# A change to a kernel

A Trainium2 kernel in Tile. Each change is traced through the code before it is run; then its result is given, and at the end why.

## The reference

~~~python
import jax, jax.numpy as jnp
from jax import lax
import numpy as np
D_MODEL = 1024
BATCH = 1
SEQ = 256
DEPTH = 2
N_META = 16
BLOCK = 128
N_PAD = BLOCK - N_META
FOX_HEADS = 8
FOX_HEAD_DIM = D_MODEL // 16
FOX_WIDTH = FOX_HEADS * FOX_HEAD_DIM
GLA_HEADS = 4
GLA_WIDTH = D_MODEL // 2
GLA_DV = GLA_WIDTH // GLA_HEADS
GLA_DK = GLA_DV // 2
GLA_KWIDTH = GLA_HEADS * GLA_DK
GLA_GATE_RANK = 16
GLA_GATE_TEMP = 16.0
D_FF = ((8 * D_MODEL // 3 + 127) // 128) * 128
RMS_EPS = 1e-6
SPLIT_SIZES = (FOX_WIDTH, FOX_WIDTH, FOX_WIDTH, FOX_HEADS, GLA_KWIDTH, GLA_KWIDTH, GLA_WIDTH, GLA_GATE_RANK, GLA_WIDTH, D_MODEL, D_MODEL)
N_IN = 3 * FOX_WIDTH + FOX_HEADS + 2 * GLA_KWIDTH + 2 * GLA_WIDTH + GLA_GATE_RANK + 2 * D_MODEL
kernel_name = "hybrid_fox_gla_macaron_meta"
def rmsnorm(x, gain):
    xf = x.astype(jnp.float32)
    y = xf * lax.rsqrt(jnp.mean(xf * xf, axis=-1, keepdims=True) + RMS_EPS)
    return (y * gain.astype(jnp.float32)).astype(x.dtype)
def swiglu(h, w_gu, w_down):
    gate, up = jnp.split(h @ w_gu, 2, axis=-1)
    return (jax.nn.silu(gate) * up) @ w_down
def to_heads(t, n_heads):
    b, l, _ = t.shape
    return t.reshape(b, l, n_heads, -1).transpose(0, 2, 1, 3)
def from_heads(t):
    b, h, l, d = t.shape
    return t.transpose(0, 2, 1, 3).reshape(b, l, h * d)
def fox_attention(q, k, v, log_f, key_valid):
    lp = q.shape[2]
    cum = jnp.cumsum(log_f, axis=-1)
    scale = FOX_HEAD_DIM ** -0.5
    outs = []
    for start in range(0, lp, BLOCK):
        end = start + BLOCK
        s = jnp.einsum('bhqd,bhkd->bhqk', q[:, :, start:end], k[:, :, :end]).astype(jnp.float32) * scale
        s = s + cum[:, :, start:end, None] - cum[:, :, None, :end]
        qpos = jnp.arange(start, end)[:, None]
        kpos = jnp.arange(end)[None, :]
        allowed = (kpos <= qpos) & (key_valid[None, :end] | (kpos == qpos))
        p = jax.nn.softmax(jnp.where(allowed, s, -jnp.inf), axis=-1)
        outs.append(jnp.einsum('bhqk,bhkd->bhqd', p.astype(v.dtype), v[:, :, :end]))
    return jnp.concatenate(outs, axis=2)
def gla_chunked(q, k, v, log_a):
    b, h, lp, dk = q.shape
    dv = v.shape[-1]
    n = lp // BLOCK
    def to_chunks(t):
        return jnp.moveaxis(t.reshape(b, h, n, BLOCK, t.shape[-1]), 2, 0)
    causal = jnp.tril(jnp.ones((BLOCK, BLOCK), dtype=bool))[:, :, None]
    def step(state, inp):
        qi, ki, vi, ai = inp
        cb = jnp.cumsum(ai, axis=2)
        qf, kf, vf = qi.astype(jnp.float32), ki.astype(jnp.float32), vi.astype(jnp.float32)
        inter = jnp.einsum('bhtk,bhkv->bhtv', qf * jnp.exp(cb), state)
        diff = cb[:, :, :, None, :] - cb[:, :, None, :, :]
        decay = jnp.exp(jnp.where(causal, diff, -jnp.inf))
        att = jnp.einsum('bhtk,bhsk,bhtsk->bhts', qf, kf, decay)
        intra = jnp.einsum('bhts,bhsv->bhtv', att, vf)
        last = cb[:, :, -1:, :]
        new_state = jnp.exp(last[:, :, 0, :, None]) * state + jnp.einsum('bhsk,bhsv->bhkv', kf * jnp.exp(last - cb), vf)
        return new_state, (inter + intra).astype(vi.dtype)
    s0 = jnp.zeros((b, h, dk, dv), jnp.float32)
    _, o = lax.scan(step, s0, (to_chunks(q), to_chunks(k), to_chunks(v), to_chunks(log_a)))
    return jnp.moveaxis(o, 0, 2).reshape(b, h, lp, dv)
def token_mixer(h, key_valid, w_in, w_alpha_up, b_alpha, b_f, g_gla_out, w_fox_o, w_gla_o, w_out):
    valid = key_valid.astype(jnp.float32)[None, :, None]
    points = np.cumsum(SPLIT_SIZES)[:-1].tolist()
    fq, fk, fv, ff, gq, gk, gv, ga, gr, g_merge_a, g_merge_b = jnp.split(h @ w_in, points, axis=-1)
    log_f = jax.nn.log_sigmoid(ff.astype(jnp.float32) + b_f.astype(jnp.float32)) * valid
    o_fox = fox_attention(to_heads(fq, FOX_HEADS), to_heads(fk, FOX_HEADS), to_heads(fv, FOX_HEADS),
                          log_f.transpose(0, 2, 1), key_valid)
    log_a = jax.nn.log_sigmoid((ga @ w_alpha_up).astype(jnp.float32) + b_alpha.astype(jnp.float32)) * (valid / GLA_GATE_TEMP)
    gk = gk * valid.astype(gk.dtype)
    o_gla = gla_chunked(to_heads(gq * (GLA_DK ** -0.5), GLA_HEADS), to_heads(gk, GLA_HEADS),
                        to_heads(gv, GLA_HEADS), to_heads(log_a, GLA_HEADS))
    o_gla = rmsnorm(o_gla, g_gla_out.reshape(GLA_HEADS, 1, GLA_DV))
    o_gla = from_heads(o_gla) * jax.nn.silu(gr)
    y = jax.nn.sigmoid(g_merge_a) * (from_heads(o_fox) @ w_fox_o) + jax.nn.sigmoid(g_merge_b) * (o_gla @ w_gla_o)
    return y @ w_out
def setup_inputs(seed: int = 0) -> dict:
    key = jax.random.key(seed)
    ks = jax.random.split(key, 21)
    def nrm(k, shape, scale):
        return jax.random.normal(k, shape, jnp.float32) * scale
    def gain(k):
        return 1.0 + nrm(k, (DEPTH, D_MODEL), 0.02)
    return {
        "x": nrm(ks[0], (BATCH, SEQ, D_MODEL), 1.0),
        "meta_tokens": nrm(ks[1], (N_META, D_MODEL), 1.0),
        "w_in": nrm(ks[2], (DEPTH, D_MODEL, N_IN), D_MODEL ** -0.5),
        "w_alpha_up": nrm(ks[3], (DEPTH, GLA_GATE_RANK, GLA_KWIDTH), GLA_GATE_RANK ** -0.5),
        "b_alpha": nrm(ks[4], (DEPTH, GLA_KWIDTH), 0.1),
        "b_f": 2.0 + nrm(ks[5], (DEPTH, FOX_HEADS), 0.1),
        "g_gla_out": 1.0 + nrm(ks[6], (DEPTH, GLA_WIDTH), 0.02),
        "w_fox_o": nrm(ks[7], (DEPTH, FOX_WIDTH, D_MODEL), FOX_WIDTH ** -0.5),
        "w_gla_o": nrm(ks[8], (DEPTH, GLA_WIDTH, D_MODEL), GLA_WIDTH ** -0.5),
        "w_out": nrm(ks[9], (DEPTH, D_MODEL, D_MODEL), D_MODEL ** -0.5),
        "w_ffn1_gu": nrm(ks[10], (DEPTH, D_MODEL, 2 * D_FF), D_MODEL ** -0.5),
        "w_ffn1_down": nrm(ks[11], (DEPTH, D_FF, D_MODEL), D_FF ** -0.5),
        "w_ffn2_gu": nrm(ks[12], (DEPTH, D_MODEL, 2 * D_FF), D_MODEL ** -0.5),
        "w_ffn2_down": nrm(ks[13], (DEPTH, D_FF, D_MODEL), D_FF ** -0.5),
        "g_pre_ffn1": gain(ks[14]),
        "g_post_ffn1": gain(ks[15]),
        "g_pre_mix": gain(ks[16]),
        "g_post_mix": gain(ks[17]),
        "g_pre_ffn2": gain(ks[18]),
        "g_post_ffn2": gain(ks[19]),
    }
def reference(x, meta_tokens, w_in, w_alpha_up, b_alpha, b_f, g_gla_out, w_fox_o, w_gla_o, w_out,
              w_ffn1_gu, w_ffn1_down, w_ffn2_gu, w_ffn2_down,
              g_pre_ffn1, g_post_ffn1, g_pre_mix, g_post_mix, g_pre_ffn2, g_post_ffn2):
    b = x.shape[0]
    pad = jnp.zeros((b, N_PAD, D_MODEL), x.dtype)
    meta = jnp.broadcast_to(meta_tokens.astype(x.dtype)[None], (b, N_META, D_MODEL))
    h = jnp.concatenate([pad, meta, x], axis=1)
    key_valid = jnp.arange(h.shape[1]) >= N_PAD
    for l in range(DEPTH):
        h = h + 0.5 * rmsnorm(swiglu(rmsnorm(h, g_pre_ffn1[l]), w_ffn1_gu[l], w_ffn1_down[l]), g_post_ffn1[l])
        mix = token_mixer(rmsnorm(h, g_pre_mix[l]), key_valid, w_in[l], w_alpha_up[l], b_alpha[l], b_f[l],
                          g_gla_out[l], w_fox_o[l], w_gla_o[l], w_out[l])
        h = h + rmsnorm(mix, g_post_mix[l])
        h = h + 0.5 * rmsnorm(swiglu(rmsnorm(h, g_pre_ffn2[l]), w_ffn2_gu[l], w_ffn2_down[l]), g_post_ffn2[l])
    return h[:, BLOCK:]
_drawn_inputs = setup_inputs
def setup_inputs(seed=0):
    import zlib
    import numpy as np
    out = dict(_drawn_inputs(seed))
    spreads = {}
    factors = {'g_gla_out': 3.001, 'g_pre_ffn2': 3.949, 'g_post_ffn2': 5.633, 'b_f': 25.488}
    for name, (base, spread) in spreads.items():
        noise = np.random.default_rng([zlib.crc32(name.encode()), seed]).standard_normal(out[name].shape)
        drawn = base * np.exp(spread * noise) if base else spread * noise
        out[name] = __import__('jax').numpy.asarray(drawn.astype(out[name].dtype))
    for name, factor in factors.items():
        out[name] = (out[name] * factor).astype(out[name].dtype)
    return out
~~~

## The kernel

This version passes the check below. Parts that the changes do not touch are left out, as marked.

~~~python
from contextlib import ExitStack
import numpy as np
import concourse.bass as bass
import concourse.tile as tile
from concourse import mybir
from concourse._compat import with_exitstack
F32 = mybir.dt.float32
F32R = mybir.dt.float32r
I32 = mybir.dt.int32
AF = mybir.ActivationFunctionType
ALU = mybir.AluOpType
AX = mybir.AxisListType
P = 128
META = 16
SEQ = 256
NT = META + SEQ
D = 1024
KC = D // P
FH, FD = 8, 64
GH, GDK, GDV = 4, 64, 128
EPS = 1e-6
NEG = -1e30
LEVELS = (64, 32, 16, 8, 4, 2, 1)
WT, WS = 1024, 512
W_BUFS, S_BUFS = 4, 10
V_PRE1, V_POST1, V_PREM, V_POSTM, V_PRE2, V_POST2 = 0, 8, 16, 24, 32, 40
V_GLA, V_BA, V_BF, NV = 48, 52, 54, 55
C_ID, C_ONE, C_MASK, C_LVL = 0, 128, 130, 402
C_SEL = C_LVL + 128 * (len(LEVELS) + 1)
C_NH = C_SEL + 8
NC = C_NH + 4
B_SM, B_GK, B_GQ, B_FK, B_FQ, B_FV, B_GV, B_GR, B_MA, B_MB, NB_IN = 0, 1, 3, 5, 9, 13, 17, 21, 25, 33, 41
TILES = ((0, 16), (16, 128), (144, 128))
@with_exitstack
def hybrid_kernel(ctx: ExitStack, tc: tile.TileContext, xT, w_in, w_al, w_fg, w_o, w_gu1, w_dn1, w_gu2, w_dn2, vecs, consts, out):
    nc = tc.nc
    depth = w_in.shape[0]
    NJ = w_gu1.shape[1] // 2
    cp = ctx.enter_context(tc.tile_pool(name="cp", bufs=1))
    wp = ctx.enter_context(tc.tile_pool(name="wp", bufs=4))
    sp = ctx.enter_context(tc.tile_pool(name="sp", bufs=2))
    ps = ctx.enter_context(tc.tile_pool(name="ps", bufs=2, space=bass.MemoryType.PSUM))
    BANKS = {"mm": 2, "pp": 2, "s": 3, "po": 1}
    def bank(tag):
        return ps.tile([P, 512], F32, tag=tag, name=tag, bufs=BANKS[tag])
    vec = cp.tile([P, depth, NV], F32, name="vec")
    nc.sync.dma_start(vec, vecs)
    h = cp.tile([P, KC, NT], F32, name="h")
    con = cp.tile([P, NC], F32, name="con")
    ident = con[:, C_ID : C_ID + P]
    one = con[:, C_ONE : C_ONE + 1]
    cmask = con[:, C_MASK : C_MASK + NT]
    nhalf = con[:, C_NH : C_NH + 4]
    ones = cp.tile([P, P], F32, name="ones")
    nc.gpsimd.memset(ones, 1.0)
    def follows(later, earlier, why):
        tc.add_manual_dep(later.ins, earlier.ins.name,
                          mybir.DependencyInfo(mybir.DependencyClass.NoSync, mybir.DependencyReason.DATA), reason=why)
    loaded = []
    def fetch(src, n=WT):
        w = wp.tile([P, WT], F32, tag="w", name="w", bufs=W_BUFS)
        nc.sync.dma_start(w[:, :n], src)
        return w
    def load_w(src, n=WT):
        return loaded.pop(0) if loaded else fetch(src, n)
    for i in range(4):
        nc.sync.dma_start(h[:, 2 * i : 2 * i + 2, :], xT[:, 2 * i : 2 * i + 2, :])
        loaded.append(fetch(w_gu1[0, i]))
    nc.scalar.dma_start(con, consts)
    held = []
    def split(w, a, b):
        n = b - a
        wh = wp.tile([P, WS], F32R, tag="wh", name="wh", bufs=S_BUFS)
        wl = wp.tile([P, WS], F32R, tag="wl", name="wl", bufs=S_BUFS)
        i = nc.scalar.copy(wh[:, :n], w[:, a:b])
        if held:
            held[1] += 1
            if held[1] >= S_BUFS:
                follows(i, held[0], "the operands of the products under way come first")
                held.clear()
        nc.vector.tensor_tensor(wl[:, :n], w[:, a:b], wh[:, :n].bitcast(F32), ALU.subtract)
        return wh, wl
    def mm3(o, w, col, x, start, stop):
        a, b = w[0][:, col : col + P], w[1][:, col : col + P]
        nc.tensor.matmul(o, a, x[0], start=start, stop=False)
        nc.tensor.matmul(o, a, x[1], start=False, stop=False)
        nc.tensor.matmul(o, b, x[0], start=False, stop=stop)
    def run(items, nk):
        def go(w, n):
            at = 0
            for a in range(0, n, WS):
                b = min(n, a + WS)
                s = split(w, a, b)
                for col in range(0, b - a, P):
                    o, x, k = items[at]
                    mm3(o, s, col, x, k == 0, k == nk - 1)
                    at += 1
        return go
    def block(src, o, xh, xl, c0):
        run([(o, (xh[:, c, c0:], xl[:, c, c0:]), c) for c in range(KC)], KC)(load_w(src), WT)
    def group(srcs, outs, xh, xl, c0):
        for i, src in enumerate(srcs):
            items = [(o, (xh[:, c, c0:], xl[:, c, c0:]), c) for c in (2 * i, 2 * i + 1) for o in outs]
            run(items, KC)(load_w(src), WT)
    def inv_rms(parts, n, factor):
        J = -(-n // P)
        while n % J:
            J += 1
        m = n // J
        st = bank("po")
        for i, part in enumerate(parts):
            for j in range(J):
                nc.tensor.matmul(st[:m, j : j + 1], part[:, j * m : (j + 1) * m], one, start=i == 0 and j == 0,
                                 stop=i == len(parts) - 1, skip_group_check=True)
        r = sp.tile([P, 4], F32, tag="r", name="r")
        rp = sp.tile([P, 4], F32, tag="rp", name="rp")
        dg = sp.tile([P, NT], F32, tag="dg", name="dg", bufs=1)
        q = 1.0 / (factor * factor)
        nc.vector.tensor_scalar(r[:m, :J], st[:m, :J], q / D, q * EPS, ALU.mult, ALU.add)
        nc.gpsimd.tensor_tensor(rp[:m, :J], r[:m, :J], nhalf[:m, :J], ALU.pow)
        d = dg[:m, :n].rearrange("p (j t) -> p j t", j=J)
        nc.vector.tensor_tensor(d, ident[:m, :m].unsqueeze(1).broadcast_to([m, J, m]),
                                rp[:m, :J].unsqueeze(2).broadcast_to([m, J, m]), ALU.mult)
        bc = bank("po")
        nc.tensor.matmul(bc[:, :n], ones[:m, :], dg[:m, :n], start=True, stop=True)
        return bc[:, :n]
    def prep(l, gcol, c0, yg=None, rb=None):
        n = NT - c0
        xh = cp.tile([P, KC, NT], F32R, tag="xh", name="xh")
        xl = cp.tile([P, KC, NT], F32R, tag="xl", name="xl")
        for c in range(KC):
            hc = h[:, c, c0:]
            if yg is not None:
                t = sp.tile([P, NT], F32, tag="t", name="t")
# ... lines 135 to 142 left out
        for c in range(KC):
            sq = sp.tile([P, NT], F32, tag="sq", name="sq", bufs=3)
# ... lines 145 to 149 left out
        rs = sp.tile([P, NT], F32, tag="rs", name="rs", bufs=1)
        nc.scalar.copy(rs[:, c0:], bc)
        return xh, xl, rs
    class Post:
        def __init__(self, l, gcol, n):
            self.l, self.g, self.n = l, gcol, n
            self.yg = cp.tile([P, KC, NT], F32, tag="yg", name="yg")
            self.acc = None
        def gain(self, m, o):
            nc.vector.tensor_scalar(self.yg[:, m, : self.n], o, vec[:, self.l, self.g + m : self.g + m + 1], None, ALU.mult)
        def add(self, m, o):
            n = self.n
            sq = sp.tile([P, NT], F32, tag="sq", name="sq", bufs=3)
            nc.scalar.activation(sq[:, :n], o, AF.Square)
            if m == KC - 1:
                self.parts, self.last = [self.acc, sq], o
                return
            self.gain(m, o)
            if m:
                nc.vector.tensor_tensor(sq[:, :n], self.acc[:, :n], sq[:, :n], ALU.add)
            self.acc = sq
        def done(self, factor):
            rb = inv_rms(self.parts, self.n, factor)
            self.gain(KC - 1, self.last)
            return self.yg, rb
    PAIRS = (("mm", "mm"), ("pp", "pp"), ("s", "s"))
    def ffn(l, w_gu, w_dn, xh, xl, rs, gcol, c0):
        n = NT - c0
        with tc.tile_pool(name="ffn", bufs=2) as fp:
            hh = fp.tile([P, NJ, NT], F32R, tag="hh", name="hh", bufs=1)
            hl = fp.tile([P, NJ, NT], F32R, tag="hl", name="hl", bufs=1)
            def act(j, pg, pu):
                tg = fp.tile([P, NT], F32, tag="tg", name="tg")
                nc.vector.tensor_tensor(tg[:, :n], pg, rs[:, c0:], ALU.mult)
                sg = fp.tile([P, NT], F32, tag="sg", name="sg")
                nc.scalar.activation(sg[:, :n], tg[:, :n], AF.Silu)
                tu = fp.tile([P, NT], F32, tag="tu", name="tu")
                nc.vector.tensor_tensor(tu[:, :n], pu, rs[:, c0:], ALU.mult)
                hd = fp.tile([P, NT], F32, tag="hd", name="hd")
                nc.vector.tensor_tensor(hd[:, :n], sg[:, :n], tu[:, :n], ALU.mult)
                nc.scalar.copy(hh[:, j, :n], hd[:, :n])
                nc.vector.tensor_tensor(hl[:, j, :n], hd[:, :n], hh[:, j, :n].bitcast(F32), ALU.subtract)
            o4 = [bank(t)[:, :n] for t in ("mm", "mm", "pp", "pp")]
            group([w_gu[l, i] for i in range(4)], o4, xh, xl, c0)
            act(0, o4[0], o4[2])
            act(1, o4[1], o4[3])
            for j in range(2, NJ):
                o2 = [bank(t)[:, :n] for t in PAIRS[j % 3]]
                for i in range(2):
                    block(w_gu[l, 2 * j + i], o2[i], xh, xl, c0)
                act(j, *o2)
            post = Post(l, gcol, n)
            for m in range(KC):
                o = bank("mm" if m % 2 else "pp")[:, :n]
                for k0 in range(0, NJ, 8):
                    k1 = min(NJ, k0 + 8)
                    w = load_w(w_dn[l, m, :, k0 * P : k1 * P], (k1 - k0) * P)
                    run([(o, (hh[:, k, :n], hl[:, k, :n]), k) for k in range(k0, k1)], NJ)(w, (k1 - k0) * P)
                post.add(m, o)
            return post.done(0.5)
    qa = cp.tile([104, FH, NT], F32, name="qa")
    ka = cp.tile([104, FH, NT], F32, name="ka")
    att = cp.tile([P, 2, 4, P], F32, name="att")
    att0 = cp.tile([META, 2, 2, META], F32, name="att0")
    nc.gpsimd.memset(qa[64:104], 0.0)
    nc.gpsimd.memset(ka[64:104], 0.0)
    nc.gpsimd.memset(att, 0.0)
    nc.gpsimd.memset(att0, 0.0)
    def head_marks():
        nc.scalar.copy(qa[64:72], con[64:72, C_SEL : C_SEL + 8].unsqueeze(2).broadcast_to([8, FH, NT]))
        nc.scalar.copy(ka[96:104], con[96:104, C_SEL : C_SEL + 8].unsqueeze(2).broadcast_to([8, FH, NT]))
    def mixer(l, xh, xl, rs, c0):
        n = NT - c0
        exps, late = [], []
        def act_exp(o, i, **k):
            exps.append(nc.scalar.activation(o, i, AF.Exp, **k))
        with tc.tile_pool(name="mix", bufs=1) as mp, tc.tile_pool(name="tmp", bufs=2) as tp:
            wal = mp.tile([16, GH * GDK], F32, name="wal")
            nc.sync.dma_start(wal, w_al[l])
            def scratch(shape, name):
                t = tp.tile([P, 832], F32, tag="p", name=name)
                k = int(np.prod(shape))
                t = t[:, :k]
                return t.rearrange("p (a b) -> p a b", a=shape[0]) if len(shape) == 2 else t
            first = ["s", "s", "s"]
            def block_of(b, c):
                o = bank(first.pop() if first else "mm")[:, : NT - c]
                block(w_in[l, b], o, xh, xl, c)
                return o
            o4 = [bank(t)[:, :NT] for t in ("mm", "mm", "pp", "pp")]
            group([w_in[l, i] for i in range(4)], o4, xh, xl, 0)
            sm = mp.tile([40, NT], F32, name="sm")
            gk = mp.tile([P, 2, NT], F32, name="gk")
            gq = mp.tile([P, 2, NT], F32, name="gq")
            G = mp.tile([P, 2, NT], F32, name="G")
            nc.vector.tensor_tensor(sm[0:16], o4[0][0:16], rs[0:16], ALU.mult)
            nc.vector.tensor_tensor(sm[32:40], o4[0][32:40], rs[32:40], ALU.mult)
            nc.vector.tensor_tensor(gk[:, 0, :], o4[1], rs, ALU.mult)
            nc.vector.tensor_tensor(gk[:, 1, :], o4[2], rs, ALU.mult)
            nc.vector.scalar_tensor_tensor(gq[:, 0, :], o4[3], GDK**-0.5, rs, ALU.mult, ALU.mult)
            def decays():
                a, b = scratch((3, NT), "lsa"), scratch((3, NT), "lsb")
                zs = [(sm[32:40], slice(32, 40), 2, V_BF)]
                for f in range(2):
                    z = bank("po")[:, :NT]
                    nc.tensor.matmul(z, wal[:, f * P : (f + 1) * P], sm[0:16], start=True, stop=True)
                    zs.append((z, slice(0, P), f, V_BA + f))
                for z, rows, f, col in zs:
                    bias = vec[rows, l, col : col + 1]
                    nc.scalar.activation(a[rows, f, :], z, AF.Abs, bias=bias)
                    nc.vector.tensor_scalar(b[rows, f, :], z, bias, 0.0, ALU.add, ALU.min)
                parts = ((slice(32, 40), 2, 3), (slice(0, P), 0, 2))
                for rows, f0, f1 in parts:
                    nc.scalar.activation(a[rows, f0:f1, :], a[rows, f0:f1, :], AF.Exp, scale=-1.0)
                for rows, f0, f1 in parts:
                    nc.scalar.activation(a[rows, f0:f1, :], a[rows, f0:f1, :], AF.Ln, bias=1.0)
                for rows, f0, f1 in parts:
                    nc.vector.tensor_tensor(b[rows, f0:f1, :], b[rows, f0:f1, :], a[rows, f0:f1, :], ALU.subtract)
                cf = a[32:40, 2, :]
                nc.vector.tensor_tensor_scan(cf, one[32:40].broadcast_to([8, NT]), b[32:40, 2, :], 0.0, ALU.mult, ALU.add)
                for f in range(2):
                    nc.vector.tensor_tensor_scan(G[:, f, :], one.broadcast_to([P, NT]), b[:, f, :], 0.0, ALU.mult, ALU.add)
                if l == 0:
                    head_marks()
                rep = cf.unsqueeze(1).broadcast_to([8, FH, NT])
                nc.scalar.copy(qa[96:104], rep)
                nc.scalar.activation(ka[64:72], rep, AF.Copy, scale=-1.0)
            def gq1():
                o = block_of(B_GQ + 1, 0)
                nc.vector.scalar_tensor_tensor(gq[:, 1, :], o, GDK**-0.5, rs, ALU.mult, ALU.mult)
            def heads(dst, b, i, scale):
                o = block_of(b, 0)
                for j in range(2):
                    s = slice(64 * j, 64 * j + 64)
                    if scale is None:
                        nc.vector.tensor_tensor(dst[0:64, 2 * i + j, :], o[s], rs[s], ALU.mult)
                    else:
                        nc.vector.scalar_tensor_tensor(dst[0:64, 2 * i + j, :], o[s], scale, rs[s], ALU.mult, ALU.mult)
            fv = [mp.tile([P, 512], F32, name=f"fv{i}") for i in range(2)]
            fvm = mp.tile([2 * META, 4, P], F32, name="fvm")
            vm = mp.tile([P, 2 * META], F32, name="vm")
            nc.gpsimd.memset(vm, 0.0)
            gv = [mp.tile([m, 512], F32, name=f"gv{i}") for i, (_, m) in enumerate(TILES)]
            vts = {}
            def values(b, i):
                o = block_of(b, 0)
                vt = tp.tile([P, NT], F32, tag="vt", name="vt")
                nc.vector.tensor_tensor(vt, o, rs, ALU.mult)
                vts[b] = vt
            def turn_fox(i):
                vt = vts.pop(B_FV + i)
                for j in range(2):
                    s = slice(64 * j, 64 * j + 64)
                    nc.scalar.copy(vm[s, META * j : META * (j + 1)], vt[s, 0:META])
                t = bank("s")
                for k in range(2):
                    nc.tensor.transpose(t[:, k * P : (k + 1) * P], vt[:, 16 + k * P : 16 + (k + 1) * P], ident)
                nc.tensor.transpose(t[: 2 * META, 2 * P : 3 * P], vm, ident)
                for k in range(2):
                    nc.scalar.copy(fv[k][:, i * P : (i + 1) * P], t[:, k * P : (k + 1) * P])
                nc.scalar.copy(fvm[:, i, :], t[: 2 * META, 2 * P : 3 * P])
            def turn_gla(i):
                vt = vts.pop(B_GV + i)
                t = bank("s")
                for k, (o, m) in enumerate(TILES):
                    nc.tensor.transpose(t[:m, k * P : (k + 1) * P], vt[:, o : o + m], ident)
                for k, (o, m) in enumerate(TILES):
                    nc.scalar.copy(gv[k][:, i * P : (i + 1) * P], t[:m, k * P : (k + 1) * P])
            gr = mp.tile([P, 4, NT], F32, name="gr")
            ag = cp.tile([P, KC, NT], F32, tag="yg", name="ag")
            bg = mp.tile([P, KC, NT], F32, name="bg")
            def sigmoid(o, i):
                late.append(nc.scalar.activation(o, i, AF.Sigmoid))
            def gate(dst, b, i):
                o = block_of(b, c0)
                nc.vector.tensor_tensor(dst[:, i, :n], o, rs[:, c0:], ALU.mult)
                if dst is gr:
                    sg = tp.tile([P, NT], F32, tag="sg", name="sg")
                    sigmoid(sg[:, :n], gr[:, i, :n])
                    nc.vector.scalar_tensor_tensor(gr[:, i, :n], gr[:, i, :n], vec[:, l, V_GLA + i : V_GLA + i + 1],
                                                   sg[:, :n], ALU.mult, ALU.mult)
                else:
                    sigmoid(dst[:, i, :n], dst[:, i, :n])
            def head_rows(x, hd):
                return x[64 * (hd % 2) : 64 * (hd % 2) + 64, hd // 2]
            def second(x, L):
                return x.rearrange("p (b u l) -> p b u l", u=2, l=L)[:, :, 1, :]
            Es = {}
            def level(i):
                L = LEVELS[i]
                o = 0 if 2 * L <= META else META
                E = tp.tile([P, 2, NT], F32, tag="E", name="E")
                Es[i] = E
                def halves(x):
                    if o == 0:
                        v = x.rearrange("p f (b u l) -> p (f b) u l", u=2, l=L)
                        return v[:, :, 0, :], v[:, :, 1, :]
                    v = x[:, :, o:].rearrange("p f (b u l) -> p f b u l", u=2, l=L)
                    return v[:, :, :, 0, :], v[:, :, :, 1, :]
# ... lines 349 to 356 left out
            def products(i):
                L = LEVELS[i]
                E = Es.pop(i)
# ... lines 360 to 373 left out
                for r in range(2):
                    for o, m, w, nq, c in ((att, P, P, 4, 0), (att0, META, META, 2, 256)):
# ... lines 376 to 381 left out
                        nc.vector.copy_predicated(dst, msk, src)
            def diagonal():
                pp = [bank("pp") for r in range(2)]
                p0 = [bank("s") for r in range(2)] if not c0 else None
# ... lines 386 to 402 left out
            am = mp.tile([META, 2, 4, P], F32, name="am")
            abc = mp.tile([P, 2, 2, P], F32, name="abc")
            ex = None
            def between_decays():
                nonlocal ex
                ex = scratch((2, 416), "ex")
# ... lines 409 to 417 left out
                nc.vector.tensor_tensor(ex[:, :, 272:416], ex[:, :, 272:416], gk[:, :, 0:144], ALU.mult)
            def between():
                pm, pb = [bank("pp") for r in range(2)], [bank("s") for r in range(2)]
                for hd in range(GH):
# ... lines 422 to 431 left out
            ofh = mp.tile([P, 4, NT], F32R, name="ofh")
            ofl = mp.tile([P, 4, NT], F32R, name="ofl")
            soft, turned = {}, {}
            SEGS = ((16, 144, 0), (144, 272, 144))
            def scores(b):
                p = scratch((2, 416), "p")
                mn = tp.tile([P, 4], F32, tag="mn", name="mn")
                s4 = tp.tile([P, 4], F32, tag="s4", name="s4")
# ... lines 440 to 454 left out
                pk = tp.tile([P, 2, 2, META], F32, tag="pk", name="pk")
                nc.scalar.copy(pk, p[:, :, 0:288].rearrange("p r (k x) -> p k r x", k=2)[:, :, :, :META])
                soft[b] = p, pk
            def turn_scores(b):
                p, pk = soft.pop(b)
                pt = tp.tile([P, 2, 384], F32, tag="pt", name="pt")
                ptm = tp.tile([2 * META, SEQ], F32, tag="ptm", name="ptm")
# ... lines 462 to 472 left out
            def weigh(b):
                pt, ptm = turned.pop(b)
                o = bank("po")
                nc.tensor.matmul(o[:, :SEQ], fvm[:, b, :], ptm, start=True, stop=False)
                for r in range(2):
                    s = slice(64 * r, 64 * r + 64)
                    v = slice(b * P + 64 * r, b * P + 64 * r + 64)
                    nc.tensor.matmul(o[s, :SEQ], fv[0][:, v], pt[:, r, 0:256], start=False, stop=False)
                    nc.tensor.matmul(o[s, P:SEQ], fv[1][:, v], pt[:, r, 256:384], start=False, stop=True)
                d = slice(META - c0, n)
                nc.scalar.copy(ofh[:, b, d], o[:, :SEQ])
                nc.vector.tensor_tensor(ofl[:, b, d], o[:, :SEQ], ofh[:, b, d].bitcast(F32), ALU.subtract)
            pm = mp.tile([META, FH, META], F32, name="pm")
            def meta_scores():
# ... lines 487 to 491 left out
                mx = tp.tile([META, FH], F32, tag="mmx", name="mmx")
                sums = tp.tile([META, FH], F32, tag="msm", name="msm")
                def every(x):
                    return x.unsqueeze(2).broadcast_to([META, FH, META])
# ... lines 496 to 501 left out
            def meta_weigh():
                t = bank("s")
                for b in range(4):
                    nc.tensor.transpose(t[: 2 * META, b * META : (b + 1) * META], pm[:, 2 * b : 2 * b + 2, :].rearrange("p a b -> p (a b)"), ident[:META, :META])
                pmT = tp.tile([2 * META, 4 * META], F32, tag="pmT", name="pmT", bufs=1)
                nc.scalar.copy(pmT, t[: 2 * META, : 4 * META])
                o = bank("s")
                for b in range(4):
                    nc.tensor.matmul(o[:, b * META : (b + 1) * META], fvm[:, b, :], pmT[:, b * META : (b + 1) * META], start=True, stop=True)
                o = o[:, : 4 * META].rearrange("p (b q) -> p b q", b=4)
                nc.scalar.copy(ofh[:, :, :META], o)
                nc.vector.tensor_tensor(ofl[:, :, :META], o, ofh[:, :, :META].bitcast(F32), ALU.subtract)
            ogh = mp.tile([P, 4, NT], F32R, name="ogh")
            ogl = mp.tile([P, 4, NT], F32R, name="ogl")
            normed = {}
            def heads_view(t):
                return t.rearrange("p a b -> p (a b)")[:, : GH * P].rearrange("p (h t) -> p h t", h=GH)
            def gla_values(k):
# ... lines 520 to 528 left out
                ss = tp.tile([P, 4], F32, tag="ss", name="ss")
                for hd in range(GH):
                    jk = tp.tile([P, P], F32, tag="jk", name="jk")
                    nc.scalar.activation(jk[:m], o[:, hd, :], AF.Square, accum_out=ss[:m, hd : hd + 1])
                nc.vector.tensor_scalar(ss[:m], ss[:m], 1.0 / GDV, EPS, ALU.mult, ALU.add)
                nc.gpsimd.tensor_tensor(ss[:m], ss[:m], nhalf[:m], ALU.pow)
                on = heads_view(tp.tile([P, 2, NT], F32, tag="E", name="on"))
                nc.vector.tensor_tensor(on[:m], o, ss[:m].unsqueeze(2).broadcast_to([m, GH, P]), ALU.mult)
                normed[k] = on
            def gla_gate(k):
                o, m = TILES[k]
                on = normed.pop(k)
                t = bank("s").rearrange("p (h t) -> p h t", h=GH)[:, :, :m]
                for hd in range(GH):
                    nc.tensor.transpose(t[:, hd, :], on[:m, hd, :], ident[:m, :m])
                og = heads_view(tp.tile([P, 2, NT], F32, tag="E", name="og"))
                d = slice(o - c0, o - c0 + m)
                nc.vector.tensor_tensor(og[:, :, :m], t, gr[:, :, d], ALU.mult)
                nc.scalar.copy(ogh[:, :, d], og[:, :, :m])
                nc.vector.tensor_tensor(ogl[:, :, d], og[:, :, :m], ogh[:, :, d].bitcast(F32), ALU.subtract)
            proj = [(gq1,)]
            for i in range(4):
                proj += [(heads, ka, B_FK + i, i, None), (heads, qa, B_FQ + i, i, FD**-0.5), (values, B_FV + i, i)]
            proj += [(values, B_GV + i, i) for i in range(4)]
            proj += [(gate, gr, B_GR + i, i) for i in range(4)]
            for i in range(KC):
                proj += [(gate, ag, B_MA + i, i), (gate, bg, B_MB + i, i)]
            extra = {}
            def at(i, f, *a):
                extra.setdefault(i, []).append((f, *a))
            at(1, decays)
            for b in range(4):
                at(5 + 3 * b, turn_fox, b)
                at(5 + 3 * b, scores, b)
                at(6 + 3 * b, turn_scores, b)
                at(7 + 3 * b, weigh, b)
            for i in range(len(LEVELS)):
                at(4 + 2 * i, level, i)
                at(5 + 2 * i, products, i)
            at(3, diagonal)
            if not c0:
                at(13, meta_scores)
                at(16, meta_weigh)
            at(17, between_decays)
            at(19, between)
            for i in range(4):
                at(15 + i, turn_gla, i)
            ks = (1, 2) if c0 else (0, 1, 2)
            for i, k in enumerate(ks):
                at(21 + 2 * i, gla_values, k)
                at(23 + 2 * i, gla_gate, k)
            for i, (f, *a) in enumerate(proj):
                for g, *b in extra.pop(i, ()):
                    g(*b)
                f(*a)
            assert not extra
            yh = cp.tile([P, KC, NT], F32R, tag="xh", name="yh")
            yl = cp.tile([P, KC, NT], F32R, tag="xl", name="yl")
            for m in range(KC):
                o2 = [bank(t)[:, :n] for t in PAIRS[m % 3]]
                items = [(o, (x[0][:, k, :n], x[1][:, k, :n]), k) for o, x in zip(o2, ((ofh, ofl), (ogh, ogl))) for k in range(4)]
                run(items, 4)(load_w(w_fg[l, m]), WT)
                nc.vector.tensor_tensor(ag[:, m, :n], ag[:, m, :n], o2[0], ALU.mult)
                nc.vector.tensor_tensor(bg[:, m, :n], bg[:, m, :n], o2[1], ALU.mult)
                nc.vector.tensor_tensor(ag[:, m, :n], ag[:, m, :n], bg[:, m, :n], ALU.add)
                nc.scalar.copy(yh[:, m, :n], ag[:, m, :n])
                nc.vector.tensor_tensor(yl[:, m, :n], ag[:, m, :n], yh[:, m, :n].bitcast(F32), ALU.subtract)
            for a in late:
                follows(a, exps[-1], "one change of the activation table")
            post = Post(l, V_POSTM, n)
            for m0, tags in ((0, ("mm", "mm", "pp", "pp")), (4, ("s", "s", "s", "mm"))):
                o4 = [bank(t)[:, :n] for t in tags]
                group([w_o[l, m0 + i] for i in range(4)], o4, yh[:, :, :n], yl[:, :, :n], 0)
                for i, o in enumerate(o4):
                    post.add(m0 + i, o)
            return post.done(1.0)
    yg = rb = None
    for l in range(depth):
        c0 = META if l == depth - 1 else 0
        x = prep(l, V_PRE1, 0, yg, rb)
        yg, rb = ffn(l, w_gu1, w_dn1, *x, V_POST1, 0)
        x = prep(l, V_PREM, 0, yg, rb)
        yg, rb = mixer(l, *x, c0)
        x = prep(l, V_PRE2, c0, yg, rb)
        yg, rb = ffn(l, w_gu2, w_dn2, *x, V_POST2, c0)
    n = SEQ
    for c in range(KC):
        y = yg[:, c, :n]
        nc.vector.tensor_tensor(y, y, rb, ALU.mult)
        eng = nc.gpsimd if c in (1, 4) else nc.vector
        eng.tensor_tensor(y, y, h[:, c, META:], ALU.add)
        q = nc.sync if c % 2 else nc.scalar
        q.dma_start(out[:, c, :], y)
def blocks(w):
    k, m = w.shape
    return np.ascontiguousarray(w.reshape(k // P, P, m // P, P).transpose(2, 1, 0, 3)).reshape(m // P, P, k)
def grouped(b, first):
    g = b[list(first)].reshape(4, P, 4, 2, P).transpose(2, 1, 3, 0, 4).reshape(4, P, WT)
    return np.concatenate([g, np.delete(b, list(first), axis=0)])
def gu_blocks(w):
    b = blocks(w)
    nj = b.shape[0] // 2
    rest = np.stack([b[:nj], b[nj:]], axis=1)[2:].reshape(-1, P, WT)
    return np.concatenate([b[[0, 1, nj, nj + 1]], rest])
def in_blocks(w):
    sizes = (512, 512, 512, 8, 256, 256, 512, 16, 512, 1024, 1024)
    at = np.concatenate([[0], np.cumsum(sizes)])
    fq, fk, fv, ff, gq, gk, gv, ga, gr, ma, mb = (w[:, a:b] for a, b in zip(at[:-1], at[1:]))
    small = np.zeros((w.shape[0], P), w.dtype)
    small[:, 0:16] = ga
    small[:, 32:40] = ff
    return blocks(np.concatenate([small, gk, gq, fk, fq, fv, gv, gr, ma, mb], axis=1))
def constants():
    c = np.zeros((P, NC), np.float32)
    c[:, C_ID : C_ID + P] = np.eye(P)
    c[:, C_ONE : C_ONE + 2] = 1.0
    i, k = np.arange(P)[:, None], np.arange(NT)[None, :]
    c[:, C_MASK : C_MASK + NT] = np.where(k <= 144 + i, 0.0, NEG)
    s, t = np.arange(P)[:, None], np.arange(P)[None, :]
    for n, L in enumerate(LEVELS):
        c[:, C_LVL + n * P : C_LVL + (n + 1) * P] = (s // (2 * L) == t // (2 * L)) & (s % (2 * L) < L) & (t % (2 * L) >= L)
    n = len(LEVELS)
    c[:, C_LVL + n * P : C_LVL + (n + 1) * P] = np.eye(P)
    c[64:72, C_SEL : C_SEL + 8] = np.eye(8)
    c[96:104, C_SEL : C_SEL + 8] = np.eye(8)
    c[:, C_NH : C_NH + 4] = -0.5
    return c
def pack(x, meta_tokens, w_in, w_alpha_up, b_alpha, b_f, g_gla_out, w_fox_o, w_gla_o, w_out, w_ffn1_gu, w_ffn1_down,
         w_ffn2_gu, w_ffn2_down, g_pre_ffn1, g_post_ffn1, g_pre_mix, g_post_mix, g_pre_ffn2, g_post_ffn2):
    depth = w_in.shape[0]
    seq = np.concatenate([meta_tokens, x[0]], axis=0)
    xT = np.ascontiguousarray(seq.reshape(NT, KC, P).transpose(2, 1, 0))
    vecs = np.zeros((P, depth, NV), np.float32)
    for col, g in ((V_PRE1, g_pre_ffn1), (V_POST1, g_post_ffn1), (V_PREM, g_pre_mix), (V_POSTM, g_post_mix),
                   (V_PRE2, g_pre_ffn2), (V_POST2, g_post_ffn2), (V_GLA, g_gla_out), (V_BA, b_alpha)):
        vecs[:, :, col : col + g.shape[1] // P] = g.reshape(depth, -1, P).transpose(2, 0, 1)
    vecs[32:40, :, V_BF] = b_f.T
    def each(f, *ws):
        return np.stack([f(*(w[l] for w in ws)) for l in range(depth)])
    return {
        "xT": xT,
        "w_in": each(lambda w: grouped(in_blocks(w), range(4)), w_in),
        "w_al": np.ascontiguousarray(w_alpha_up),
        "w_fg": each(lambda a, b: np.concatenate([blocks(a), blocks(b)], axis=2), w_fox_o, w_gla_o),
        "w_o": each(lambda w: np.concatenate([grouped(b, range(4)) for b in np.split(blocks(w), 2)]), w_out),
        "w_gu1": each(lambda w: grouped(gu_blocks(w), range(4)), w_ffn1_gu),
        "w_dn1": each(blocks, w_ffn1_down),
        "w_gu2": each(lambda w: grouped(gu_blocks(w), range(4)), w_ffn2_gu),
        "w_dn2": each(blocks, w_ffn2_down),
        "vecs": vecs,
        "consts": constants(),
    }
def kernel(**inputs):
    import concourse.bacc as bacc
    from concourse.bass_utils import run_bass_kernel_spmd
    arrays = pack(**{k: np.asarray(v) for k, v in inputs.items()})
    nc = bacc.Bacc("TRN2", target_bir_lowering=False, num_devices=1)
    args = [nc.dram_tensor(f"in_{k}", a.shape, mybir.dt.from_np(a.dtype), kind="ExternalInput").ap() for k, a in arrays.items()]
    args.append(nc.dram_tensor("out_0", (P, KC, SEQ), F32, kind="ExternalOutput").ap())
    with tile.TileContext(nc) as tc:
        hybrid_kernel(tc, *args)
    r = run_bass_kernel_spmd(nc, [{f"in_{k}": a for k, a in arrays.items()}], core_ids=[0])
    y = r.results[0]["out_0"]
    return np.ascontiguousarray(y.transpose(2, 1, 0)).reshape(1, SEQ, D)
~~~

## The check

Each version is built for the chip and then run in the instruction-level simulator with its race detector on. The run must end, and the outputs must be finite and agree with the reference within bounds. A version can fail by a data race, a semaphore race, a deadlock, NaN or inf, wrong values, a read of memory that it has not written, or a refusal by the build. The simulator fills memory that was never written with NaN and refuses most reads of bytes that still belong to an earlier tile. Tile gives a tile its slot at its first write; tiles of one tag take their slots in the order in which the code first writes them, while other ready work may be reordered; a deadlock over slots is found when the kernel is built. The race detector takes semaphore waits and drains, with what follows from them, as order. Queue order serves between TensorE's matmuls and transposes, except in the row-tile case below; on another engine it does not order a compute instruction's write after an earlier compute instruction's read, whatever the distance. It also counts as data races, when nothing orders them, two engines on one PSUM bank and 32-partition quadrant, reads included; two matmuls from different row tiles of one tiling mode into one bank and quadrant; and two Pool instructions in which different Q7 cores both read or both write the same 16 partitions, the cores being counted from each operand's start partition. A wait on an engine's compute instruction covers its earlier compute instructions. Most reads of SBUF or PSUM bytes last written under another tensor's name are refused, padding included.

## Change 1, to the kernel above

~~~diff
--- before.py
+++ after.py
@@ -25,14 +25,12 @@
 W_BUFS, S_BUFS = 4, 10
 V_PRE1, V_POST1, V_PREM, V_POSTM, V_PRE2, V_POST2 = 0, 8, 16, 24, 32, 40
 V_GLA, V_BA, V_BF, NV = 48, 52, 54, 55
-C_ID, C_ONE, C_MASK, C_LVL = 0, 128, 130, 402
-C_SEL = C_LVL + 128 * (len(LEVELS) + 1)
-C_NH = C_SEL + 8
-NC = C_NH + 4
+C_ID, C_MASK, C_LVL = 0, 128, 400
+NC = C_LVL + 128 * (len(LEVELS) + 1)
 B_SM, B_GK, B_GQ, B_FK, B_FQ, B_FV, B_GV, B_GR, B_MA, B_MB, NB_IN = 0, 1, 3, 5, 9, 13, 17, 21, 25, 33, 41
 TILES = ((0, 16), (16, 128), (144, 128))
 @with_exitstack
-def hybrid_kernel(ctx: ExitStack, tc: tile.TileContext, xT, w_in, w_al, w_fg, w_o, w_gu1, w_dn1, w_gu2, w_dn2, vecs, consts, out):
+def hybrid_kernel(ctx: ExitStack, tc: tile.TileContext, xT, w_in, w_al, w_fg, w_o, w_gu1, w_dn1, w_gu2, w_dn2, vecs, consts, marks, out):
     nc = tc.nc
     depth = w_in.shape[0]
     NJ = w_gu1.shape[1] // 2
@@ -48,25 +46,28 @@
     h = cp.tile([P, KC, NT], F32, name="h")
     con = cp.tile([P, NC], F32, name="con")
     ident = con[:, C_ID : C_ID + P]
-    one = con[:, C_ONE : C_ONE + 1]
     cmask = con[:, C_MASK : C_MASK + NT]
-    nhalf = con[:, C_NH : C_NH + 4]
     ones = cp.tile([P, P], F32, name="ones")
     nc.gpsimd.memset(ones, 1.0)
+    one = ones[:, 0:1]
+    nhalf = cp.tile([P, 4], F32, name="nhalf")
+    nc.scalar.activation(nhalf, ones[:, 0:4], AF.Copy, scale=-0.5)
     def follows(later, earlier, why):
         tc.add_manual_dep(later.ins, earlier.ins.name,
                           mybir.DependencyInfo(mybir.DependencyClass.NoSync, mybir.DependencyReason.DATA), reason=why)
     loaded = []
-    def fetch(src, n=WT):
+    def fetch(src, n=WT, step=WT):
         w = wp.tile([P, WT], F32, tag="w", name="w", bufs=W_BUFS)
-        nc.sync.dma_start(w[:, :n], src)
+        for a in range(0, n, step):
+            nc.sync.dma_start(w[:, a : min(n, a + step)], src[:, a : min(n, a + step)])
         return w
     def load_w(src, n=WT):
         return loaded.pop(0) if loaded else fetch(src, n)
     for i in range(4):
-        nc.sync.dma_start(h[:, 2 * i : 2 * i + 2, :], xT[:, 2 * i : 2 * i + 2, :])
-        loaded.append(fetch(w_gu1[0, i]))
-    nc.scalar.dma_start(con, consts)
+        for c in (2 * i, 2 * i + 1):
+            nc.sync.dma_start(h[:, c, :], xT[:, c, :])
+        loaded.append(fetch(w_gu1[0, i], step=WT if i else WS))
+    nc.sync.dma_start(con, consts)
     held = []
     def split(w, a, b):
         n = b - a
@@ -215,9 +216,8 @@
     nc.gpsimd.memset(ka[64:104], 0.0)
     nc.gpsimd.memset(att, 0.0)
     nc.gpsimd.memset(att0, 0.0)
-    def head_marks():
-        nc.scalar.copy(qa[64:72], con[64:72, C_SEL : C_SEL + 8].unsqueeze(2).broadcast_to([8, FH, NT]))
-        nc.scalar.copy(ka[96:104], con[96:104, C_SEL : C_SEL + 8].unsqueeze(2).broadcast_to([8, FH, NT]))
+    nc.gpsimd.dma_start(qa[64:72], marks)
+    nc.gpsimd.dma_start(ka[96:104], marks)
     def mixer(l, xh, xl, rs, c0):
         n = NT - c0
         exps, late = [], []
@@ -269,11 +269,11 @@
                 nc.vector.tensor_tensor_scan(cf, one[32:40].broadcast_to([8, NT]), b[32:40, 2, :], 0.0, ALU.mult, ALU.add)
                 for f in range(2):
                     nc.vector.tensor_tensor_scan(G[:, f, :], one.broadcast_to([P, NT]), b[:, f, :], 0.0, ALU.mult, ALU.add)
-                if l == 0:
-                    head_marks()
-                rep = cf.unsqueeze(1).broadcast_to([8, FH, NT])
-                nc.scalar.copy(qa[96:104], rep)
-                nc.scalar.activation(ka[64:72], rep, AF.Copy, scale=-1.0)
+                nf = sm[32:40]
+                nc.vector.tensor_scalar(nf, cf, -1.0, None, ALU.mult)
+                for hd in range(FH):
+                    nc.gpsimd.dma_start(qa[96:104, hd, :], cf)
+                    nc.gpsimd.dma_start(ka[64:72, hd, :], nf)
             def gq1():
                 o = block_of(B_GQ + 1, 0)
                 nc.vector.scalar_tensor_tensor(gq[:, 1, :], o, GDK**-0.5, rs, ALU.mult, ALU.mult)
@@ -596,11 +596,14 @@
             for a in late:
                 follows(a, exps[-1], "one change of the activation table")
             post = Post(l, V_POSTM, n)
-            for m0, tags in ((0, ("mm", "mm", "pp", "pp")), (4, ("s", "s", "s", "mm"))):
-                o4 = [bank(t)[:, :n] for t in tags]
-                group([w_o[l, m0 + i] for i in range(4)], o4, yh[:, :, :n], yl[:, :, :n], 0)
-                for i, o in enumerate(o4):
-                    post.add(m0 + i, o)
+            o4 = [bank(t)[:, :n] for t in ("mm", "mm", "pp", "pp")]
+            group([w_o[l, i] for i in range(4)], o4, yh[:, :, :n], yl[:, :, :n], 0)
+            for m, o in enumerate(o4):
+                post.add(m, o)
+            for m in range(4, KC):
+                o = bank("s")[:, :n]
+                block(w_o[l, m], o, yh[:, :, :n], yl[:, :, :n], 0)
+                post.add(m, o)
             return post.done(1.0)
     yg = rb = None
     for l in range(depth):
@@ -641,7 +644,6 @@
 def constants():
     c = np.zeros((P, NC), np.float32)
     c[:, C_ID : C_ID + P] = np.eye(P)
-    c[:, C_ONE : C_ONE + 2] = 1.0
     i, k = np.arange(P)[:, None], np.arange(NT)[None, :]
     c[:, C_MASK : C_MASK + NT] = np.where(k <= 144 + i, 0.0, NEG)
     s, t = np.arange(P)[:, None], np.arange(P)[None, :]
@@ -649,9 +651,6 @@
         c[:, C_LVL + n * P : C_LVL + (n + 1) * P] = (s // (2 * L) == t // (2 * L)) & (s % (2 * L) < L) & (t % (2 * L) >= L)
     n = len(LEVELS)
     c[:, C_LVL + n * P : C_LVL + (n + 1) * P] = np.eye(P)
-    c[64:72, C_SEL : C_SEL + 8] = np.eye(8)
-    c[96:104, C_SEL : C_SEL + 8] = np.eye(8)
-    c[:, C_NH : C_NH + 4] = -0.5
     return c
 def pack(x, meta_tokens, w_in, w_alpha_up, b_alpha, b_f, g_gla_out, w_fox_o, w_gla_o, w_out, w_ffn1_gu, w_ffn1_down,
          w_ffn2_gu, w_ffn2_down, g_pre_ffn1, g_post_ffn1, g_pre_mix, g_post_mix, g_pre_ffn2, g_post_ffn2):
@@ -677,6 +676,7 @@
         "w_dn2": each(blocks, w_ffn2_down),
         "vecs": vecs,
         "consts": constants(),
+        "marks": np.ascontiguousarray(np.broadcast_to(np.eye(FH, dtype=np.float32)[:, :, None], (FH, FH, NT))),
     }
 def kernel(**inputs):
     import concourse.bacc as bacc
~~~

### Trace

1. Hunks in order.
 - Constants: `C_ONE`, `C_SEL`, `C_NH` go, the mask stays at 128, `C_LVL` becomes 400, and `NC` = 400 + 1024 = 1424 (was 1438). The signature gains `marks`.
 - Setup: `one` becomes `ones[:, 0:1]`; `nhalf` becomes a new [128, 4] tile written by ScalarE. `fetch` gains `step`. `h` is loaded in 8 DMAs, the first weight tile in two, and `con` from the sync queue.
 - `head_marks` is replaced by two Pool DMAs into `qa[64:72]` and `ka[96:104]`.
 - `decays`: two ScalarE replications become one VectorE negate into `sm[32:40]` and 16 Pool DMAs.
 - End of `mixer`: the second group of four `w_o` tiles becomes four `block` calls on `bank("s")`.
 - `constants()` loses the dropped columns; `pack` gains `"marks"`.

2. Constants layout. `constants()` writes the identity at 0..127, the mask at 128..399 (272 columns), and levels at 400 + 128n for n = 0..7, ending at 1424 = `NC`. Both sides use the same names, so this agrees. Some uses of `con` and `cmask` lie in left-out lines of products, diagonal, scores and others, and nothing is guessed about them.

3. `one`. Who writes it? `nc.gpsimd.memset(ones, 1.0)` covers all 128 partitions and columns. The readers are `inv_rms` (a [128, 1] moving operand in SBUF) and the scans through `one[32:40].broadcast_to([8, NT])` and `one.broadcast_to([P, NT])`. The former column also held 1.0. The scan for `cf` has `one[32:40]` and `b[32:40]` in the same quadrant. Values and placement hold.

4. `nhalf`. `nc.scalar.activation(nhalf, ones[:, 0:4], AF.Copy, scale=-0.5)` writes -0.5 in all [128, 4]. It is read as `nhalf[:m, :J]` by Pool; J is 3 for n = 272 (J rises until it divides: 272 % 3 = 2, so J = 4, m = 68) and 2 for n = 256. The value 3 just named is only the starting one; J = 4 is used and fits in 4 columns. The source is the memset tile, and the cross-engine wait comes from Tile. Space: `con` shrinks by 56 bytes, the new tile holds 16 bytes of data; even with padding there is no growth.

5. `fetch` with `step`. For i = 0 the step is 512: a = 0 gives columns 0:512, a = 512 gives 512:1024. Each half of `w` is written before `split` reads that half, as tracked accesses. For i = 1..3 and all later loads step = 1024, with n ≤ 1024 (the last `w_dn` piece: k0 = 16, k1 = 22, n = 768), so one DMA covers `w[:, :768]`. The four preloaded tiles fill `W_BUFS` = 4 and `load_w` pops them first in order. Nothing waits on a slot here.

6. `h` and `con`. `for c in (2 * i, 2 * i + 1)` covers c = 0..7 once each. `con` on the sync queue follows four weight tiles already holding slots, so it is not behind any blocked fetch.

7. Marks. The host array is eye(8) broadcast to [8, 8, 272]; row p, head h holds 1 where p == h. The destinations `qa[64:72]` and `ka[96:104]` are [8, 8, 272], fp32 to fp32, partition in dim 0. Does the memset of `qa[64:104]` land later? It is written earlier in the code over the same bytes, so it is a tracked write-after-write and Tile waits for it. The old ScalarE copies gave the same content from `C_SEL`. The dictionary order ends `consts`, `marks`, matching the parameters before `out`.

8. Replication in `decays`. `nf = sm[32:40]`; its former content was read by the `AF.Abs` activation and the `tensor_scalar` giving `b[32:40, 2]`. Is overwriting it a race? Those are tracked reads, and the negate comes after them through the chain a, b, `cf`; the logged data dependence goes Abs → Exp → Ln → subtract → scan → `nf`. The matmuls read `sm[0:16]`, other partitions. In layer 1 `sm` is a fresh tile of a new pool. VectorE input `cf` begins at partition 32 and so does its output.

9. The DMAs: `qa[96:104, hd, :]` from `cf` [8, 272], hd = 0, 4, 7 all plain [8, 272] copies. Partition shift 32 → 96 is free in a DMA. Old: row 96+j of every head held cf[j], and `ka[64+j]` held -cf[j]; the new loops give the same. Each destination differs, so the 16 do not collide. The `cf` scratch slot (tag `p`, 2 slots) is held until the DMAs finish; they wait only on the scan and the negate, so later `p` tiles can proceed. In layer 1 the rewrite of `qa[96:104]` waits on layer 0's score readers, tracked as well.

10. Last hunk, banks. The group takes mm, mm, pp, pp. Then m = 4..7 each take an `s` bank, of three; m = 7 reuses the slot of m = 4, freed after its `Square` and `gain`. At m = 7 `post.last` is kept until `done`, while `inv_rms` uses `po`. No cycle: nothing m = 7 needs waits on m = 7. The `sq` ring is unchanged in kind.

11. Last hunk, layout. What does `block(w_o[l, m], ...)` expect? Its items are `(o, (xh[:, c, c0:], ...), c) for c in range(KC)`, walking 128-column pieces: piece c must be the weights of contraction chunk c for the one output block m. That is what `blocks(w)` yields. What does `pack` supply? `"w_o": each(lambda w: np.concatenate([grouped(b, range(4)) for b in np.split(blocks(w), 2)]), w_out)`, a line in no hunk. The second half, blocks 4..7, is still passed through `grouped`.

12. By hand: `grouped` reshapes to (block, P, pair, 2, P) and transposes to (pair, P, 2, block, P). So `w_o[l, 4]` holds pieces: chunk 0 for outputs 4, 5, 6, 7, then chunk 1 for outputs 4, 5, 6, 7. `block` at m = 4 multiplies piece 0 (chunk 0, output 4) by x chunk 0, correct; piece 1 (chunk 0, output 5) by x chunk 1, wrong; piece 4 (chunk 1, output 4) by x chunk 4, wrong. At m = 7 the tile holds chunks 6 and 7, and only its last piece (chunk 7, output 7) meets the right chunk and output. Could the old grouped use have matched? Yes: the removed `group([w_o[l, m0 + i] ...])` with m0 = 4 used `c in (2 * i, 2 * i + 1)` over four outputs, the layout still packed. The first half still matches its `group` call.

13. Effect. Shapes are all [128, 1024], so neither build nor simulator objects. Features 512..1023 of `y @ w_out` are sums of mismatched products in both layers. The values are finite and of ordinary size, so the norm stays finite, but half the mixer's output is unrelated to the reference, and its norm factor is applied to the residual. This is far beyond rounding.

14. Weighing. The setup, marks and replication hunks close on printed writers and tracked dependences. The layout mismatch is certain on every schedule and gives no error before the comparison. The forecast is a run that ends with finite, wrong outputs.

Verdict before the run: it gives wrong values (chance of passing: 3 in 100).

### Result

The version gave wrong values.

~~~text
output 0 (1, 256, 1024): relative error 9.672e-01 (under 2e-2 is asked for); farthest at (0, 165, 262): -13.30581283569336 for 8.017033576965332
~~~

## Trying a fix

Steps 11 to 13 found it: the `w_o` packing does not match `block`. The 9.672e-01 is that mismatch. The farthest element, token 165, feature 262, lies below 512, because the normalization and layers after the mixer spread the damage from outputs 512..1023. Packing must group only blocks 0..3.

~~~diff
--- before.py
+++ after.py
@@ -670,5 +670,5 @@
         "w_al": np.ascontiguousarray(w_alpha_up),
         "w_fg": each(lambda a, b: np.concatenate([blocks(a), blocks(b)], axis=2), w_fox_o, w_gla_o),
-        "w_o": each(lambda w: np.concatenate([grouped(b, range(4)) for b in np.split(blocks(w), 2)]), w_out),
+        "w_o": each(lambda w: grouped(blocks(w), range(4)), w_out),
         "w_gu1": each(lambda w: grouped(gu_blocks(w), range(4)), w_ffn1_gu),
         "w_dn1": each(blocks, w_ffn1_down),
~~~

`grouped(blocks(w), range(4))` keeps the four grouped tiles that `group` reads and appends blocks 4..7 plain, with contraction chunk c in piece c, as `block` reads them. The shape stays [8, 128, 1024], so no instruction, slot or wait changes. The failed run already got through build and simulation to the comparison. The remaining risk is a second value fault hidden by the first, in the marks or the replication; both were recounted and agree. Chance of passing: 95 in 100.

The patched version passed the check.

The run confirms that the repacked `w_o` cures the fault: every tile now has the piece order that its consumer walks. It adds no order and gives up no part of the change. No other place shows the slip: the first four tiles keep their grouped form. The marks and the replication in `decays` passed only together with the rest, so no run proves them alone. The patched version was not run on a chip.

## Why change 1 failed

The deciding rule comes from the code: piece c of a tile handed to `block` must hold the weights of contraction chunk c for its one output block. Before the change, both halves of `w_o` were read by `group`, so packing both with `grouped` was right. Equal tile shapes hid the change of consumer. A chip would compute the same wrong products, because the arithmetic is in the program itself (not run).

The trace in hindsight. The forecast was right, and by the real cause: steps 11 and 12 compared the unchanged `"w_o"` line with the items of `block` and worked out the pieces correctly. Step 1 is false in "the mask stays at 128": `C_MASK` was 130 and moves to 128. Step 2 recounts the new layout correctly, so nothing follows from it. Step 4 first says "J is 3 for n = 272" and corrects itself in place to J = 4, m = 68. Step 9 is too narrow in "they wait only on the scan and the negate": the 16 DMAs also write bytes that `nc.gpsimd.memset(qa[64:104], 0.0)` and `nc.gpsimd.memset(ka[64:104], 0.0)` wrote earlier, and in layer 1 they wait on the readers of layer 0, as the step's own last sentence says for `qa`; the verdict does not rest on it. Step 13 is wrong in "its norm factor is applied to the residual": the factor scales the mixer's output, and that product is added to the residual `h`. The factor is taken over all 1024 features, so features 0..511 are damaged too. Step 2 leaves the uses of `con` in left-out lines open; the patched version passed with those lines as they were, so the new constants layout serves them too.

To carry over. When a change moves some weight tiles from one kind of product to another, such as from `group` to `block`, check the host packing of exactly those tiles, even if its line is in no hunk: equal shapes hide a piece order that no longer matches.
